# A change to a kernel

A Trainium2 kernel in raw Bass. Each change is traced through the code before it is run; then its result is given, and at the end why.

## The inputs

From the reference program:

~~~python
D_MODEL = 1024
BATCH = 1
SEQ = 256
DEPTH = 1
MEM_LEN = 256
MEM_HEADS = 4
MEM_HEAD_DIM = D_MODEL // MEM_HEADS
A_HEADS = 8
A_HEAD_DIM = 64
A_WIDTH = A_HEADS * A_HEAD_DIM
MOBA_BLOCK = 256
MOBA_TOPK = 3
B_HEADS = 4
B_QK_DIM = 64
B_V_DIM = 2 * B_QK_DIM
B_QK_WIDTH = B_HEADS * 2 * B_QK_DIM
B_WIDTH = B_HEADS * B_V_DIM
MIX_WIDTH = A_WIDTH + B_WIDTH
IN_WIDTH = 3 * A_WIDTH + 2 * B_QK_WIDTH + B_WIDTH
IN_SPLITS = [A_WIDTH, 2 * A_WIDTH, 3 * A_WIDTH, 3 * A_WIDTH + B_QK_WIDTH, 3 * A_WIDTH + 2 * B_QK_WIDTH]
N_ATT_HEADS = A_HEADS + B_HEADS
REL_BUCKETS = 32
REL_MAX_DIST = 128
D_FF = -(-8 * D_MODEL // (3 * 256)) * 256
Q_BLOCK = 128
EPS = 1e-6
NEG_INF = -1e30
DEPTH_2 = 2
HEAD_DIM = 64
ATTN_Q_HEADS = 8
ATTN_KV_HEADS = 2
ATTN_GROUP = ATTN_Q_HEADS // ATTN_KV_HEADS
WINDOW = 128
ATTN_BLOCK = 128
ROPE_THETA = 10000.0
ATTN_WIDTH = ATTN_Q_HEADS * HEAD_DIM
KV_WIDTH = ATTN_KV_HEADS * HEAD_DIM
CONV_WIDTH = D_MODEL // 2
SHORT_CONV_K = 3
GLA_HEADS = 4
def setup_inputs(seed=0):
    out = dict(first_inputs(seed))
    for name, value in second_inputs(seed + 1).items():
        if name != "x":
            out[name + "_2"] = value
    return out
def setup_inputs(seed=0):
    import zlib
    import numpy as np
    out = dict(_drawn_inputs(seed))
    spreads = {}
    factors = {'moba_out_g': 3.037,
     'diff_subln_g': 3.437,
     'cross_norm_g': 8.0,
     'mem_norm_g': 8.0,
     'ffn_norm_g': 3.022,
     'ffn_conv_b_2': 3.083,
     'ple_norm_2': 5.677,
     'hy_q_norm_2': 8.0,
     'hy_k_norm_2': 8.0,
     'gla_gate_bias_2': 2.961,
     'gla_o_norm_2': 3.019,
     'hy_sinks_2': 6.493}
    for name, (base, spread) in spreads.items():
        noise = np.random.default_rng([zlib.crc32(name.encode()), seed]).standard_normal(out[name].shape)
        drawn = base * np.exp(spread * noise) if base else spread * noise
        out[name] = __import__('jax').numpy.asarray(drawn.astype(out[name].dtype))
    for name, factor in factors.items():
        out[name] = (out[name] * factor).astype(out[name].dtype)
    return out
~~~

## The kernel

This version passes the check below. Parts that the changes do not touch are left out, as marked.

~~~python
from contextlib import ExitStack
import math
import numpy as np
import concourse.bass as bass
from concourse import mybir
F32 = mybir.dt.float32
F32R = mybir.dt.float32r
I32 = mybir.dt.int32
U8 = mybir.dt.uint8
ALU = mybir.AluOpType
ACT = mybir.ActivationFunctionType
AX_X = mybir.AxisListType.X
P = 128
T = 256
TT = T // P
DM = 1024
KT = DM // P
FF = 2816
FT = FF // P
U = 3
CHUNK = 16 * P
# ... lines 22 to 44 left out
CONV_COL = N_PARAM
N_CONV = 2 * 3 * 2 * FT
CONVB_COL = CONV_COL + N_CONV
N_PCOLS = CONVB_COL + 2 * 2 * FT
PHASES = [("w_in", 12, 0), ("w_ck", 4, 0), ("w_out", 4, 0), ("w_cq", 4, 0), ("w_cv", 4, 0), ("w_co", 4, 0),
# ... lines 50 to 55 stand in the diff
for _name, _k, _over_k in PHASES:
    FIRST[_name], COUNT[_name], FIRST_OUT[_name] = _c, _k, _o
    _c += _k
    _o += 0 if _over_k else _k
CHUNKS = _c
class Counts:
    def __init__(self, engine):
        self.engine, self.taken, self.sent = engine, {}, {}
        self.per_turn = {}
    def next(self, sem, events=1):
        self.taken[sem] = self.taken.get(sem, 0) + events
        return self.taken[sem]
    def one(self, sem):
        self.sent[sem] = self.sent.get(sem, 0) + 1
        return 1
    def each(self, n, body, peel=3, ahead_of_loop=None):
        def counts():
            return [(d, s, v) for d in (self.taken, self.sent) for s, v in d.items()]
        peel = min(peel, n)
        for j in range(peel):
            before = {(id(d), s): v for d, s, v in counts()}
            body(j, j % U)
        turns = (n - peel) // U
        if turns < 2:
            turns = 0
        if turns:
            start = [(d, s, v, v - before.get((id(d), s), 0)) for d, s, v in counts() if s not in self.per_turn]
            start_turn = {s: self.taken[s] for s in self.per_turn}
            if ahead_of_loop:
                ahead_of_loop()
            with self.engine.Fori(0, turns) as turn:
                for s, v in start_turn.items():
                    self.taken[s] = turn * self.per_turn[s] + v
                for u in range(U):
                    for d, s, v, step in start:
                        if step:
                            d[s] = turn * (U * step) + (v + u * step)
                    body(turn * U + (peel + u), (peel + u) % U)
            for d, s, v, step in start:
                d[s] = v + turns * U * step
            for s, v in start_turn.items():
                self.taken[s] = turns * self.per_turn[s] + v
        for j in range(peel + turns * U, n):
            body(j, j % U)
def program(nc, io, out):
    with ExitStack() as stack:
        place = {"at": (nc.sbuf_base + 31) // 32 * 32}
        def at(name, offset, shape, dtype=F32):
            return nc.alloc_sbuf_tensor_at(name, [P] + shape, dtype, offset=offset)
# ... lines 105 to 110 left out
        w_hi = sb("w_hi", [U, CHUNK], F32R)
        w_lo = sb("w_lo", [U, CHUNK], F32R)
# ... lines 113 to 116 left out
        A, B = (a_hi, a_lo), (b_hi, b_lo)
# ... lines 118 to 133 left out
        both_g = sb("both_g", [KT])
# ... lines 135 to 146 left out
        H = place["at"]
# ... lines 148 to 150 left out
        KB = 1024
# ... lines 152 to 160 left out
        still = at("still", TR + 12 * KB, [T])
        lam_in = at("lam_in", H + 10 * KB, [4, 64])
        lam_mul = at("lam_mul", H + 11 * KB, [2, 64])
        bias_rows = at("bias_rows", H + 24 * KB, [N_DIST])
        onehot = at("onehot", H + 42 * KB, [N_DIST])
        table = at("table", H + 43 * KB + 512, [ATT_HEADS])
        mem_t = at("mem_t", H + 44 * KB, [KT, T])
# ... lines 168 to 176 stand in the diff
        hid = at("hid", TR + 9 * KB, [U, T])
        CONV_T = 2 + T
        conv_in = at("conv_in", TR, [U, 2, CONV_T])
        conv_out = at("conv_out", TR + 6208, [U, 2, T])
        conv_tap = at("conv_tap", B_AT, [U, 2, T])
# ... lines 182 to 228 left out
        G = [stack.enter_context(nc.psum_tensor(f"g{i}", [P, 512], F32)) for i in range(U)]
        D = [stack.enter_context(nc.psum_tensor(f"d{i}", [P, 512], F32)) for i in range(5)]
        STAT = 4
        bias_dram = nc.dram_tensor("bias_dram", (SKEW, ATT_HEADS * N_DIST), F32, kind="Internal").ap()
        def sem(name):
            return stack.enter_context(nc.semaphore(name))
        loaded = [sem(f"loaded{i}") for i in range(U)]
        hi_done, lo_done = sem("hi_done"), sem("lo_done")
        piece_loaded = [sem(f"piece_loaded{i}") for i in range(4)]
        piece_hi, piece_lo, got_table = sem("piece_hi"), sem("piece_lo"), sem("got_table")
        chunk_done, evicted = sem("chunk_done"), sem("evicted")
        full_dve, full_act = sem("full_dve"), sem("full_act")
# ... lines 241 to 246 stand in the diff
        mixed_ready = sem("mixed_ready")
        lam_dots_done, lam_exp_done = sem("lam_dots_done"), sem("lam_exp_done")
        gate_done, act_done, tap_done, conv_done = sem("gate_done"), sem("act_done"), sem("tap_done"), sem("conv_done")
        hid_done, hid_hi_done, hid_split = sem("hid_done"), sem("hid_hi_done"), sem("hid_split")
        p_hi_done, p_split = sem("p_hi_done"), sem("p_split")
        angles_done, rope_done, qk_gained, qk_rotated, sink_done = (
            sem(s) for s in ("angles_done", "rope_done", "qk_gained", "qk_rotated", "sink_done"))
        lr_full, lr_hi_done, lr_split, o_squared = sem("lr_full"), sem("lr_hi_done"), sem("lr_split"), sem("o_squared")
        lr_ready, logit_done, soft_done, decay_done, expo_done, level_ready, gla_scores_done, silu_done = (
            sem(s) for s in ("lr_ready", "logit_done", "soft_done", "decay_done", "expo_done", "level_ready",
                             "gla_scores_done", "silu_done"))
        got_x = [sem(f"got_x{i}") for i in range(KT // 2)]
        got_const, got_par, got_conv, got_mem, got_bias, got_small, got_rope, got_p, got_gla, got_swap, got_kswap = (sem(s) for s in (
            "got_const", "got_par", "got_conv", "got_mem", "got_bias", "got_small", "got_rope", "got_p", "got_gla", "got_swap", "got_kswap"))
        still_ready = sem("still_ready")
        half_done, half_evicted = sem("half_done"), sem("half_evicted")
        hy_eps_done, conv_tapped, x_gained = sem("hy_eps_done"), sem("conv_tapped"), sem("x_gained")
        bias_stored, masked_row, out_stored = sem("bias_stored"), sem("masked_row"), sem("out_stored")
        cleared = sem("cleared")
        act_own, dve_own, pool_own = sem("act_own"), sem("dve_own"), sem("pool_own")
# ... lines 267 to 279 left out
        def tile_at(ap, j):
            return flat(ap)[:, bass.ds(j * T, T)]
        def as_tiles(ap, width=T):
            return ap.rearrange("p (f t) -> p f t", t=width)
        def pair_at(ap, j):
            return as_tiles(flat(ap)[:, bass.ds(j * 2 * T, 2 * T)])
        def right_halves(ap, n):
            return ap.rearrange("p (b x t) -> p b x t", x=2, t=n)[:, :, 1, :]
        def score_bank(b, t):
            return b if t else (STAT, 0)[b]
        def maps_of(b, t):
            return range(b % 2 + 4 * (b // 2), 4 * (b // 2) + (4 if t else 8), 2)
# ... lines 292 to 297 stand in the diff
        def piece(c, i):
            n = CHUNK // PIECES[c]
            return slice(i * n, (i + 1) * n)
        def piece_count(c, i):
            return i + 1 if c == 0 else PIECES[0] + i
        block = stack.enter_context(nc.Block())
        @block.sync
        def _(sp):
            count = Counts(sp)
            def load(c, slot):
                if reused(c):
                    sp.wait_ge(lo_done, c - (U - 1))
                sp.dma_start(raw[:, slot, :], io["weights"][bass.ds(c, 1)].rearrange("o p c -> p (o c)")).then_inc(loaded[slot], 16)
# ... lines 311 to 317 left out
            for i in range(PIECES[0]):
                landed = loaded[0] if i == PIECES[0] - 1 else piece_loaded[i]
                sp.dma_start(raw[:, 0, piece(0, i)], io["weights"][0][:, piece(0, i)]).then_inc(landed, 16)
            sp.dma_start(onehot[0:N_BUCKETS + 1, :], io["onehot"]).then_inc(got_table, 16)
            sp.dma_start(table[0:N_BUCKETS, :], io["rel_bias_table"]).then_inc(got_table, 16)
            for i in range(PIECES[1]):
                landed = loaded[1] if i == PIECES[1] - 1 else piece_loaded[PIECES[0] - 1 + i]
                sp.dma_start(raw[:, 1, piece(1, i)], io["weights"][1][:, piece(1, i)]).then_inc(landed, 16)
# ... lines 326 to 347 left out
            sp.wait_ge(evicted, FIRST_OUT["hy_in"] + 2)
# ... lines 349 to 362 left out
            stream(FIRST["gla_in"], FIRST["down2"])
            sp.dma_start(p_in[:], io["p_t"][1]).then_inc(got_p, 16)
            stream(FIRST["down2"], CHUNKS)
            parts = [slice(0, 2), slice(2, 4), slice(4, 6), slice(6, 7), slice(7, 8)]
            for i, part in enumerate(parts):
                sp.wait_ge(x_gated, len(parts) + i + 1)
                sp.dma_start(out[:, part, :], x[:, part, :]).then_inc(out_stored, 16)
            sp.wait_ge(out_stored, 16 * len(parts))
        @block.tensor
# ... lines 372 to 378 stand in the diff
            def fill(b, last, full, drained):
                if last is not None:
                    last.then_inc(full, 1)
                due[drained] = due.get(drained, 0) + 1
                free_at[b] = (drained, due[drained])
                return free_at[b]
            def mm(out, lhsT, rhs, start=True, stop=True):
                return pe.matmul(out, lhsT, rhs, start=start, stop=stop, skip_group_check=True)
            def turn(out, src, n=P):
                return pe.transpose(out, src, ident[0:n, 0:n])
            def chunk(name, j, jm, moving, fresh=False, between=None, at_k=None):
                c, n = j + FIRST[name], j + FIRST_OUT[name]
                slot, bank = (FIRST[name] + jm) % U, G[(FIRST_OUT[name] + jm) % U]
                pieces = PIECES[c] if isinstance(c, int) and c < len(PIECES) else 1
                if pieces == 1:
# ... lines 394 to 399 stand in the diff
                    elif pieces > 1 and k % (KT // pieces) == 0:
                        pe.wait_ge(piece_lo, piece_count(c, k // (KT // pieces)))
                    if k == at_k:
                        between()
                    if fresh:
                        pe.wait_ge(x_split, count.next(x_split))
                    for f in range(2):
                        cols = slice(k * 2 * P + f * P, k * 2 * P + (f + 1) * P)
                        to = bank[:, f * T:(f + 1) * T]
# ... lines 409 to 411 left out
                last.then_inc(chunk_done, 1)
            def chunk_halves(name, j, moving):
                c, n = j + FIRST[name], j + FIRST_OUT[name]
                slot = c % U
                pe.wait_ge(lo_done, c + 1)
# ... lines 417 to 427 left out
            def chunk_tokens(name, j, x_parts, half, between=None, at_k=None):
                c, n = j + FIRST[name], j + FIRST_OUT[name] - half
                slot = c % U
                pe.wait_ge(lo_done, c + 1)
# ... lines 432 to 443 left out
                last.then_inc(chunk_done, 1)
            def turn_scale(scale, evictions):
# ... lines 446 to 449 left out
                fill(STAT, last, full_dve, drained_dve)
            def chunk_k(name, j, jm, moving, k0):
                c, slot = j + FIRST[name], (FIRST[name] + jm) % U
                first = isinstance(j, int) and j == 0
                final = isinstance(j, int) and j == COUNT[name] - 1
                pe.wait_ge(lo_done, c + 1)
                order = [(h, f) for f in range(KT) for h in range(2)] if final else [(h, f) for h in range(2) for f in range(KT)]
                for h, f in order:
                    if first and h == 0 and f % 2 == 0:
                        acquire(f // 2)
                    to = D[f // 2][:, (f % 2) * T:(f % 2 + 1) * T]
                    cols = slice(h * DM + f * P, h * DM + (f + 1) * P)
                    m_hi, m_lo = (tile_at(m, k0 + h) for m in moving)
# ... lines 463 to 473 stand in the diff
                fill(bank, mm(D[bank][:, 0:T], ones, squares[0][:, 0:T]), full_dve, mean_done)
            def outputs(name, moving):
                def body(j, jm):
                    early = isinstance(j, int)
                    chunk(name, j, jm, moving, fresh=early and j == 0)
                    if early and j == 1:
                        norm_sum()
                count.each(COUNT[name], body)
# ... lines 482 to 484 left out
            for j in range(W_IN_Q):
# ... lines 486 to 489 left out
                if j == 0:
# ... lines 491 to 493 left out
                    fill(0, by_distance, full_act, drained_act)
# ... lines 495 to 499 left out
            def score_tiles(q, key, q0, t):
                keys, per_bank = (t + 1) * P, 2 if t else 4
                for pair in range(0, 4 if t else 2, 2):
                    for b in (pair, pair + 1):
                        acquire(score_bank(b, t))
                    for i in range(per_bank):
                        for b in (pair, pair + 1):
                            m, bank = maps_of(b, t)[i], score_bank(b, t)
                            half = slice((m % 2) * 64, (m % 2) * 64 + 64)
                            last = mm(D[bank][:, i * keys:(i + 1) * keys], q[half, q0 + m // 2, t * P:(t + 1) * P], key(m)[half, 0:keys])
                            if i == per_bank - 1:
                                fill(bank, last, full_dve, drained_dve)
            def weigh_values(heads, values, place_of, per_bank, probs, probs_t):
                turned = {}
                for step in range(heads // 2 + 1):
                    if step < heads // 2:
                        for h in (2 * step, 2 * step + 1):
# ... lines 517 to 520 left out
                            turned[h] = fill(b, last, full_act, drained_act)
                    if step >= 1:
                        pair = (2 * step - 2, 2 * step - 1)
# ... lines 524 to 532 left out
                        if pair[1] % per_bank == per_bank - 1:
                            fill(b, last, full_act, drained_act)
# ... lines 535 to 555 left out
            pe.wait_ge(evicted, COUNT["w_in"])
# ... lines 557 to 571 left out
            for h in range(4):
                pe.wait_ge(evicted, FIRST_OUT["w_cq"] + h + 1)
# ... lines 574 to 578 left out
                fill(h, last, full_dve, drained_dve)
            turned = {}
            def turn_probs(h):
# ... lines 582 to 587 left out
                turned[h] = fill(h % 2, last, full_act, drained_act)
            for j in range(COUNT["w_cv"]):
                chunk_tokens("w_cv", j, B, j % 2, between=lambda: [turn_probs(0), turn_probs(1)], at_k=4 if j == 3 else None)
            for h in range(4):
                b = 2 + h % 2
                pe.wait_ge(*turned[h])
                pe.wait_ge(evicted, FIRST_OUT["w_cv"] + 2 * (h // 2) + 2)
                acquire(b)
                for d in range(2):
                    to, v = D[b][:, d * T:(d + 1) * T], slice((2 * h + d) * P, (2 * h + d + 1) * P)
                    mm(to, mem_v[:, 0, v], probs_t[:, h, 0:T], True, False)
                    last = mm(to, mem_v[:, 1, v], probs_t[:, h, T:2 * T], False, True)
                last.then_inc(full_act, 1)
                free_at[b] = (x_split, count.taken[x_split] + 2 * (h + 1))
                if h < 2:
                    turn_probs(h + 2)
            for j in range(COUNT["w_co"]):
# ... lines 605 to 614 stand in the diff
                if j == 1:
                    norm_sum()
            pe.wait_ge(sq_for_pe, count.next(sq_for_pe, 3))
            acquire(0)
            fill(0, mm(D[0][:, 0:T], half_ones, hy_rot[:, 4, :]), full_dve, mean_done)
            pe.wait_ge(hy_eps_done, 1)
            acquire(3)
            for t in range(TT):
                tokens = slice(t * P, (t + 1) * P)
# ... lines 624 to 627 left out
            pe.wait_ge(evicted, FIRST_OUT["hy_in"] + 3)
# ... lines 629 to 631 left out
            hy_v_turned = fill(1, last, full_act, drained_act)
# ... lines 633 to 640 left out
                chunk("hy_in", j, j % U, A, between=lambda: score_tiles(hy_qk, hy_key, 0, 0), at_k=3 if j == 6 else None)
# ... lines 642 to 646 left out
            def embedding(layer, moving):
                pe.wait_ge(p_split, count.next(p_split))
                chunk_k(f"proj{layer}", 0, 0, (p_hi, p_lo), 0)
                for b in range(4):
                    fill(b, None, None, drained_dve)
# ... lines 652 to 681 left out
            for b in (1, 2):
# ... lines 683 to 686 left out
                fill(b, last, full_dve, drained_dve)
# ... lines 688 to 690 left out
            def gla_level(i):
                if i == 0:
                    pe.wait_ge(evicted, FIRST_OUT["gla_in"] + 4)
                else:
                    pe.wait_ge(level_ready, count.next(level_ready))
                for t in range(TT):
# ... lines 697 to 705 left out
                    fill(b, last, full_dve, drained_dve)
# ... lines 707 to 713 left out
            pe.wait_ge(evicted, FIRST_OUT["gla_in"] + 8)
            pe.wait_ge(gla_scores_done, count.next(gla_scores_done))
            for b in range(4):
# ... lines 717 to 723 left out
                fill(b, last, full_act, drained_act)
# ... lines 725 to 739 left out
        def _(act):
            count = Counts(act)
            count.per_turn = {s: 16 for s in loaded}
            def fn(out, in_, func=ACT.Copy, **kw):
                return act.activation(out, in_, func, **kw)
            def split_hi(c, slot):
# ... lines 746 to 748 left out
                if reused(c):
                    act.wait_ge(chunk_done, c - (U - 1))
                fn(w_hi[:, slot, :], raw[:, slot, :]).then_inc(hi_done, 1)
            def ahead(name, j, jm):
                split_hi(j + (FIRST[name] + AHEAD), (FIRST[name] + jm + AHEAD) % U)
            def out_count(name, j):
                return j + (FIRST_OUT[name] + 1)
            def loop(n, body, peel=3, function=ACT.Copy):
                count.each(n, body, peel, lambda: act.preload_act_table(function))
            def hi_parts(moving, first, src, gains=None):
                for f in range(len(src)):
                    scale = {} if gains is None else {"scale": gains[f]}
                    fn(moving[0][:, first + f, :], src[f], **scale).then_inc(x_hi_done, 1)
            def prep_pair(moving, gain, g0, src, i):
                hi_parts(moving, 2 * i, [src[:, 2 * i + f, :] for f in range(2)], [pcol(gain, g0 + 2 * i + f) for f in range(2)])
                squares(i, src)
            def squares(i, src, to=SQUARES, gain=None):
                to = to[i]
                if gain is None:
                    last = fn(to, flat(src[:, 2 * i:2 * i + 2, :]), ACT.Square)
                else:
# ... lines 770 to 779 stand in the diff
                rough_rstd()
            def rough_rstd(width=T, m=mean_sq, r=rough, preload=True, means=1):
                if preload:
                    act.preload_act_table(ACT.Abs_reciprocal_sqrt)
                act.wait_ge(mean_done, count.next(mean_done, means))
                fn(r[:, 0:width], m[:, 0:width], ACT.Abs_reciprocal_sqrt).then_inc(rough_done, 1)
# ... lines 786 to 790 left out
            def from_bank(out, in_):
                act.wait_ge(full_act, count.next(full_act))
                fn(out, in_).then_inc(drained_act, count.one(drained_act))
# ... lines 794 to 809 left out
            def square_of(att, squared):
                def after(i):
                    fn(sq[:, i, :], flat(att[:, 2 * i:2 * i + 2, :]), ACT.Square).then_inc(squared, 1)
# ... lines 813 to 821 left out
            def piece_to_hi(c, i):
# ... lines 823 to 827 left out
                fn(w_hi[:, c, piece(c, i)], raw[:, c, piece(c, i)]).then_inc(hi_done if last else piece_hi, 1)
# ... lines 829 to 840 left out
            for j in range(1, W_IN_Q):
                if j > 1:
                    ahead("w_in", j, j % U)
                if j == 1:
                    act.wait_ge(lam_dots_done, count.next(lam_dots_done))
                    fn(lam_exp[:], lam_dot[:], ACT.Exp).then_inc(lam_exp_done, 1)
# ... lines 847 to 868 left out
            act.wait_ge(chunk_done, COUNT["w_in"])
# ... lines 870 to 890 left out
                if step >= 1:
                    h = step - 1
                    act.wait_ge(full_act, count.next(full_act))
                    hi_parts(A, 2 * h, [D[2 + h % 2][:, d * T:(d + 1) * T] for d in range(2)])
# ... lines 895 to 908 stand in the diff
                fn(cos_t[:], rope_r[:, 1, :], ACT.Sin).then_inc(rope_done, 1)
            def gated_body(j, jm):
                early = isinstance(j, int)
                if early and j == 0:
                    opening("up0")
                elif not early or j > 1:
                    ahead("up0", j, jm)
                act.wait_ge(gate_done, count.next(gate_done))
                fn(gate_act[:, jm, :], gate_z[:, jm, :], ACT.Silu).then_inc(act_done, 1)
                if not isinstance(j, int) or j >= 1:
# ... lines 919 to 926 stand in the diff
                ahead("hy_in", j, j % U)
            def queries_and_keys(i):
                act.wait_ge(chunk_done, FIRST["hy_in"] + i + 1)
                bank = G[(FIRST_OUT["hy_in"] + i) % U]
                tiles = slice(2 * i, min(2 * i + 2, 5))
                fn(flat(hy_rot[:, tiles, :]), bank[:, 0:(tiles.stop - tiles.start) * T], ACT.Square).then_inc(sq_for_pe, 1)
                for f in range(tiles.start, tiles.stop):
                    gain = pcol("hy_k_norm_2" if f == 4 else "hy_q_norm_2")
# ... lines 935 to 954 left out
            for t, cols in ((1, slice(P, 3 * P)), (0, slice(0, P))):
                act.wait_ge(max_done, count.next(max_done))
                fn(hy_sink[:, t, :], hy_sink[:, t, :], ACT.Exp).then_inc(sink_done, 1)
# ... lines 958 to 963 left out
            act.wait_ge(evicted, out_count("hy_in", 7))
# ... lines 965 to 972 left out
            def conv_ffn(layer, moving, ple_moving):
# ... lines 974 to 976 left out
                def gelu(j, jm):
                    act.wait_ge(conv_done, count.next(conv_done))
                    fn(conv_gelu[:, jm % U, :], conv_out[:, jm % U, 0, :], ACT.Gelu).then_inc(act_done, 1)
                def body(j, jm):
                    early = isinstance(j, int)
                    if early and j == 0:
                        opening(name)
                        ahead(name, 2, 2)
                    elif not early or j > 2:
                        ahead(name, j, jm)
                    act.wait_ge(evicted, out_count(name, j))
                    for f in range(2):
                        fn(conv_out[:, jm, f, :], conv_in[:, jm, f, 2:2 + T], ACT.Identity,
                           scale=column(CONV_COL, (2, 3), f, j), bias=column(CONVB_COL, (0, 1), f, j))
                    for f in range(2):
                        last = fn(conv_tap[:, jm, f, :], conv_in[:, jm, f, 0:T], scale=column(CONV_COL, (0, 3), f, j))
                    last.then_inc(tap_done, 1)
                    if not early or j >= 2:
                        hidden_hi(j - 2, jm + 1, conv_hid)
                    if not early or j >= 1:
                        gelu(j - 1, jm + 2)
                act.wait_ge(got_conv, 16)
                loop(FT, body, 4, ACT.Gelu)
                hidden_hi(FT - 2, (FT - 2) % U, conv_hid)
                ahead(f"down{layer}", 0, 0)
                gelu(FT - 1, (FT - 1) % U)
# ... lines 1003 to 1010 stand in the diff
                rough_rstd()
                act.preload_act_table(ACT.Sigmoid)
                for j in range(COUNT[gate] - 1):
                    act.wait_ge(evicted, out_count(gate, j))
                    fn(flat(ple_sig[:, j % 2, :, :]), flat(ple_z[:, j % 2, :, :]), ACT.Sigmoid).then_inc(act_done, 1)
                    ahead(gate, j + 1, (j + 1) % U)
                    if layer == 1 and j == 1:
                        act.wait_ge(got_gla, count.next(got_gla, 16 * 3))
                        fn(flat(gla_wlr_hi), flat(gla_wlr)).then_inc(lr_hi_done, 1)
# ... lines 1020 to 1022 left out
                for f in range(2):
# ... lines 1024 to 1027 left out
                    fn(ple_sig[:, 1, f, :], ple_z[:, 1, f, :], ACT.Sigmoid).then_inc(act_done, 1)
# ... lines 1029 to 1036 left out
            def decays(i):
                act.wait_ge(decay_done, count.next(decay_done))
                e = flat((gla_e, gla_z)[i % 2])
                fn(e, e, ACT.Exp, scale=1.0 / 16.0).then_inc(expo_done, 1)
# ... lines 1041 to 1045 left out
            fn(flat(gla_e), flat(gla_e), ACT.Exp).then_inc(act_own, count.one(act_own))
            act.wait_ge(act_own, count.sent[act_own])
            fn(flat(gla_e), flat(gla_e), ACT.Ln, bias=ones[:, 0:1]).then_inc(soft_done, 1)
# ... lines 1049 to 1061 left out
            for b in range(4):
                from_bank(flat(gla_o[:, 2 * b:2 * b + 2, :]), D[b][:])
                act.wait_ge(drained_act, count.sent[drained_act])
                fn(head_squares(b), flat(gla_o[:, 2 * b:2 * b + 2, :]), ACT.Square).then_inc(o_squared, 1)
# ... lines 1066 to 1080 left out
        def _(dve):
# ... lines 1082 to 1084 left out
            def add(out, a, b):
                return dve.tensor_tensor(out, a, b, ALU.add)
            def sub(out, a, b):
                return dve.tensor_tensor(out, a, b, ALU.subtract)
            def fused(out, a, scalar, b, op0, op1):
                return dve.scalar_tensor_tensor(out, a, scalar, b, op0, op1)
            def split_lo(c, slot):
# ... lines 1092 to 1094 left out
                sub(w_lo[:, slot, :], raw[:, slot, :], w_hi[:, slot, :].bitcast(F32)).then_inc(lo_done, 1)
            def ahead(name, j, jm):
                split_lo(j + (FIRST[name] + AHEAD), (FIRST[name] + jm + AHEAD) % U)
            def bank_of(name, j, jm):
                dve.wait_ge(chunk_done, j + (FIRST[name] + 1))
                return as_tiles(G[(FIRST_OUT[name] + jm) % U][:])
            def lo_parts(moving, first, src, gains=None):
                for f in range(len(src)):
                    dve.wait_ge(x_hi_done, count.next(x_hi_done))
                    hi, lo = moving[0][:, first + f, :].bitcast(F32), moving[1][:, first + f, :]
                    if gains is None:
                        sub(lo, src[f], hi).then_inc(x_split, 1)
                    else:
                        fused(lo, src[f], gains[f], hi, ALU.mult, ALU.subtract).then_inc(x_split, 1)
            def prep_pair(moving, gain, g0, src, i):
                lo_parts(moving, 2 * i, [src[:, 2 * i + f, :] for f in range(2)], [pcol(gain, g0 + 2 * i + f) for f in range(2)])
            def prep(moving, gain, g0=0, src=x):
                for i in range(KT // 2):
                    prep_pair(moving, gain, g0, src, i)
            def mean(bank, features, width=T, m=mean_sq):
                dve.wait_ge(full_dve, count.next(full_dve))
                dve.tensor_scalar(m[:, 0:width], D[bank][:, 0:width], 1.0 / features, EPS, ALU.mult, ALU.add).then_inc(mean_done, count.one(mean_done))
# ... lines 1117 to 1153 left out
            def residual(name, moving, gain, g0=0, split_first=True):
                for j in range(COUNT[name]):
                    pair = x[:, 2 * j:2 * j + 2, :]
# ... lines 1157 to 1182 left out
            def evict_tokens(name, j, to, scale):
                dve.wait_ge(chunk_done, j + FIRST[name] + 1)
                for t in range(TT):
                    bank = G[(j - 1 + t + FIRST_OUT[name]) % U]
# ... lines 1187 to 1222 left out
            def score_tiles(s, bias, scale=QK_SCALE):
                for t, cols in ((1, TILE1), (0, TILE0)):
                    for b in range(4 if t else 2):
                        maps = maps_of(b, t)
                        dve.wait_ge(full_dve, count.next(full_dve))
                        fused(s[:, maps.start:maps.stop:2, cols], as_tiles(D[score_bank(b, t)][:], (t + 1) * P), scale,
                                        bias(maps, slice(0 if t else P, 2 * P)), ALU.mult, ALU.add).then_inc(drained_dve, count.one(drained_dve))
# ... lines 1230 to 1256 left out
            add(sq[:, 0, :], sq[:, 0, :], sq[:, 1, :]).then_inc(dve_own, count.one(dve_own))
            dve.wait_ge(dve_own, count.sent[dve_own])
            add(sq[:, 0, 0:T], sq[:, 0, 0:T], sq[:, 0, T:2 * T]).then_inc(sq_total, 1)
# ... lines 1260 to 1263 left out
            dve.wait_ge(full_dve, count.next(full_dve))
            dve.tensor_scalar(mean_sq[:, 0:T], D[1][:, 0:T], 1.0 / (4 * P), EPS, ALU.mult, ALU.add).then_inc(dve_own, count.one(dve_own))
            dve.tensor_scalar(mean_sq[:, T:2 * T], D[1][:, T:2 * T], 1.0 / DM, EPS, ALU.mult, ALU.add).then_inc(mean_done, count.one(mean_done))
            for t, cols, width in ((1, TILE1, 2 * P), (0, TILE0, P)):
# ... lines 1268 to 1273 left out
                add(scores[:, 0:4, cols], scores[:, 0::2, cols], scores[:, 1::2, cols]).then_inc(probs_done, 1)
# ... lines 1275 to 1285 left out
            for b, (m, r) in enumerate(((mean_sq, rough), (sq[:, 0, :], sq[:, 1, :]))):
                refine(m, 2 * T, m, r)
                tiles = att_b[:, 2 * b:2 * b + 2, :]
                mul(tiles, tiles, as_tiles(m[:, 0:2 * T])).then_inc(mixed_ready, count.one(mixed_ready))
# ... lines 1290 to 1300 left out
            for b in range(4):
                dve.wait_ge(full_dve, count.next(full_dve))
                dve.tensor_scalar(scores_mem[:, b:8:4, :], as_tiles(D[b][:]), 0.0625, None, ALU.mult).then_inc(drained_dve, count.one(drained_dve))
# ... lines 1304 to 1309 left out
            normalise(scores_mem, 0, slice(0, T), T).then_inc(probs_done, 1)
            for j in (1, 2, 3):
                mem_values(j)
            for h in range(4):
                dve.wait_ge(x_hi_done, count.taken[x_hi_done] + 2)
                lo_parts(A, 2 * h, [D[2 + h % 2][:, d * T:(d + 1) * T] for d in range(2)])
            residual("w_co", B, "ffn_norm_g")
# ... lines 1317 to 1341 stand in the diff
            def rope_angles(i):
                two_pi, magic = 2.0 * math.pi, 1.5 * 2.0 ** 23
                c1 = 6.28125
                c2 = float(np.round((two_pi - c1) * 2.0 ** 21) * 2.0 ** -21)
# ... lines 1346 to 1368 left out
            def gated_hid(j, jm):
                dve.wait_ge(act_done, count.next(act_done))
                dve.wait_ge(evicted, j + (FIRST_OUT["up0"] + 1))
# ... lines 1372 to 1400 left out
            dve.wait_ge(full_dve, count.next(full_dve))
            fused(hy_eps[:], D[2][:, 0:T], 64.0 * EPS / DM, hy_eps[:], ALU.mult, ALU.add).then_inc(hy_eps_done, 1)
# ... lines 1403 to 1406 left out
            dve.tensor_scalar(mean_sq[:, 0:T], mean_sq[:, 0:T], EPS, None, ALU.add).then_inc(mean_done, count.one(mean_done))
# ... lines 1408 to 1414 left out
            mul(hy[:, 5, :], G[(FIRST_OUT["hy_in"] + 2) % U][:, T:2 * T], rstd_mem[:]).then_inc(evicted, count.one(evicted))
# ... lines 1416 to 1418 left out
            dve.wait_ge(full_dve, count.next(full_dve))
            add(hy_kmean[:], D[0][:, 0:T], hy_eps[:]).then_inc(mean_done, count.one(mean_done))
            dve.wait_ge(full_dve, count.next(full_dve))
# ... lines 1422 to 1427 left out
            add(hy_qk[:], hy_cos[:], hy_swap[:]).then_inc(dve_own, count.one(dve_own))
# ... lines 1429 to 1435 left out
            for t, cols in score_tiles(hy_scores, lambda maps, c: over(window[:, c], len(maps)), 1.0):
# ... lines 1437 to 1443 left out
                sub(hy_sink[:, t, :], sinks[:], row_max[:, t, :]).then_inc(max_done, 1)
            hy_evict(5, rstd_mem_sq)
            ahead("hy_in", 6, 0)
            for t, cols, width in ((1, TILE1, 2 * P), (0, TILE0, P)):
                dve.wait_ge(sink_done, count.next(sink_done))
                dve.wait_ge(exp_done, count.next(exp_done))
                add(row_sum[:, t, :], row_sum[:, t, :], hy_sink[:, t, :]).then_inc(dve_own, count.one(dve_own))
# ... lines 1451 to 1492 left out
            def conv_ffn(layer, ple_moving):
# ... lines 1494 to 1508 left out
                def body(j, jm):
                    early = isinstance(j, int)
                    if early and j == 0:
                        opening(name)
                    mul(conv_in[:, jm, :, 2:2 + T], bank_of(name, j, jm), over(rstd[:], 2)).then_inc(evicted, count.one(evicted))
                    if not early or j >= 2:
                        conv_hidden(j - 2, jm + 1)
                    if not early or j >= 3:
                        hidden_lo(j - 3, jm, conv_hid)
                    if not early or j >= 1:
                        taps(j - 1, jm + 2)
                    if early and j == 0:
                        ahead(name, 2, 2)
                    elif not early or j > 2:
                        ahead(name, j, jm)
# ... lines 1524 to 1539 left out
                def finish(j):
                    dve.wait_ge(act_done, count.next(act_done))
                    m, pair = ple_mul[:, j % 2, :, :], x[:, 2 * j:2 * j + 2, :]
# ... lines 1543 to 1556 left out
                def half_evict(f):
# ... lines 1558 to 1561 left out
                    bank = (G[(FIRST_OUT[gate] + 3) % U], D[STAT])[f]
# ... lines 1563 to 1686 left out
            dve.wait_ge(full_dve, count.next(full_dve))
            dve.tensor_copy(gla_s[:, 2, :, :], as_tiles(D[0][:], P)).then_inc(gla_scores_done, 1)
# ... lines 1689 to 1727 left out
            sub(w_lo[:, c % U, first_half], raw[:, c % U, first_half], w_hi[:, c % U, first_half].bitcast(F32)).then_inc(dve_own, count.one(dve_own))
# ... lines 1729 to 1735 left out
            sub(w_lo[:, c % U, second_half], raw[:, c % U, second_half], w_hi[:, c % U, second_half].bitcast(F32)).then_inc(lo_done, 1)
# ... lines 1737 to 1739 left out
        def _(pool):
# ... lines 1741 to 1768 left out
def layout(inputs):
# ... lines 1770 to 1772 left out
    def over_outputs(w):
        return w.reshape(KT, P, -1, 2 * P).transpose(2, 1, 0, 3).reshape(-1, P, CHUNK)
    def over_tokens(w):
        return w.reshape(2, KT // 2, P, -1, 4 * P).transpose(3, 0, 2, 1, 4).reshape(-1, P, CHUNK)
    def with_values(w, first, last):
        return np.concatenate([over_outputs(w[:, :first]), over_tokens(w[:, first:last]), over_outputs(w[:, last:])])
    def gate_and_up(gate, up):
        both = np.stack([gate.reshape(KT, P, FT, P), up.reshape(KT, P, FT, P)], axis=3)
# ... lines 1781 to 1786 stand in the diff
        "w_in": np.concatenate([with_values(a["w_in"][0][:, :DM * 3 // 2], DM, DM * 3 // 2),
# ... lines 1788 to 1800 stand in the diff
    vectors = [np.concatenate([a[name].reshape(-1)] * (2 if name in twice else 1)).reshape(-1, P) for name, _ in PARAMS]
    vectors += [a["ffn_conv_w_2"].reshape(-1, P), a["ffn_conv_b_2"].reshape(-1, P)]
    moved = {
        "weights": np.concatenate([weights[name] for name, _, _ in PHASES]),
        "par": np.concatenate(vectors).T, "x_t": features_first(a["x"][0]), "mem_t": features_first(a["mem"][0]),
        "p_t": np.stack([features_first(v[0]) for v in a["p_2"]]),
        "gla_w_lr": gla_w[:, low_rank:low_rank + 16].reshape(KT, P, 16).transpose(1, 0, 2)}
# ... lines 1808 to 1821 left out
~~~

## The check

Each version is built for the chip and then run in the instruction-level simulator with its race detector on. The run must end, and the outputs must be finite and agree with the reference within bounds. A version can fail by a data race, a semaphore race, a deadlock, NaN or inf, wrong values, a read of memory that it has not written, or a refusal by the build. The simulator fills memory that was never written with NaN and refuses most reads of bytes that still belong to an earlier tile.

## Change 1, to the kernel above

~~~diff
--- before.py
+++ after.py
@@ -50,6 +50,7 @@
           ("up0", FT, 0), ("down0", FT // 2, 1), ("hy_in", 9, 0), ("hy_out", 4, 0), ("up1", FT, 0),
           ("down1", FT // 2, 1), ("proj1", 1, 1), ("gate1", 4, 0), ("gla_in", 12, 0), ("gla_out", 4, 0),
           ("up2", FT, 0), ("down2", FT // 2, 1), ("proj2", 1, 1), ("gate2", 4, 0)]
+AFTER_DOWN = {"down0": "hy_in", "down1": "gate1", "down2": "gate2"}
 W_IN_Q = 6
 FIRST, COUNT, FIRST_OUT = {}, {}, {}
 _c = _o = 0
@@ -168,9 +169,8 @@
         q_mem = at("q_mem", H + 24 * KB, [KT, T])
         C = (at("c_hi", H + 32 * KB, [KT, T], F32R), at("c_lo", H + 44 * KB, [KT, T], F32R))
         scores_mem = at("scores_mem", H + 32 * KB, [8, T])
-        hid_hi = at("hid_hi", H, [FT, T], F32R)
+        hid_both = at("hid_both", H, [FT * 2 * T], F32R)
         gain_sq = at("gain_sq", H + 26 * KB, [4, 2 * T])
-        hid_lo = at("hid_lo", H + 22 * KB, [FT, T], F32R)
         gate_z = at("gate_z", TR, [U, T])
         up_z = at("up_z", TR + 3 * KB, [U, T])
         gate_act = at("gate_act", TR + 6 * KB, [U, T])
@@ -241,6 +241,7 @@
         drained_dve, drained_act = sem("drained_dve"), sem("drained_act")
         x_ready, x_gated = sem("x_ready"), sem("x_gated")
         x_hi_done, x_split = sem("x_hi_done"), sem("x_split")
+        low_added = sem("low_added")
         sq_done, sq_total, sq_for_pe, att_squared = sem("sq_done"), sem("sq_total"), sem("sq_for_pe"), sem("att_squared")
         mean_done, rough_done = sem("mean_done"), sem("rough_done")
         max_done, exp_done, probs_done = sem("max_done"), sem("exp_done"), sem("probs_done")
@@ -292,6 +293,12 @@
         restart = flat(gla_w[0])
         def head_squares(b):
             return sq[:, b, :] if b < 2 else flat(gla_w[1])[:, (b - 2) * 2 * T:(b - 1) * 2 * T]
+        def hid_at(part, k):
+            return hid_both[:, bass.ds(k * (2 * T) + part * T, T)]
+        def down_bank(name, f):
+            if f < KT // 2:
+                return D[f]
+            return D[STAT] if f == KT - 1 else G[(FIRST_OUT[AFTER_DOWN[name]] + f - KT // 2) % U]
         TURN_BANKS = (0, 1, STAT)
         SQUARES = [sq_sum[:], sq[:, 0, :], sq[:, 1, :], newton[:]]
         GAIN_SQUARES = [gain_sq[:, i, :] for i in range(KT // 2)]
@@ -372,7 +379,7 @@
         def _(pe):
             count = Counts(pe)
             due = {}
-            free_at = {}
+            free_at, ring_free_at = {}, {}
             def acquire(b):
                 if b in free_at:
                     pe.wait_ge(*free_at[b])
@@ -394,6 +401,9 @@
                     pe.wait_ge(lo_done, c + 1)
                 if reused(n):
                     pe.wait_ge(evicted, n - (U - 1))
+                ring = (FIRST_OUT[name] + jm) % U
+                if ring in ring_free_at:
+                    pe.wait_ge(x_ready, ring_free_at.pop(ring))
                 for k in range(KT):
                     if pieces > 1 and k == KT - KT // pieces:
                         pe.wait_ge(lo_done, c + 1)
@@ -463,11 +473,42 @@
                     mm(to, w_hi[:, slot, cols], m_hi, first and h == 0 and f % 2 == 0, False)
                     mm(to, w_hi[:, slot, cols], m_lo, False, False)
                     last = mm(to, w_lo[:, slot, cols], m_hi, False, final and h == 1)
-                    if final and h == 1 and f in (1, 3, 5) and name[:4] == "down":
-                        fill(f // 2, last, full_dve, x_ready)
                 last.then_inc(chunk_done, 1)
-                if final and name[:4] == "down":
-                    fill(3, None, None, x_ready)
+            def down_chunk(name, j):
+                c, after = j + FIRST[name], AFTER_DOWN[name]
+                units = [divmod(u, FT) for u in range(4 * j, 4 * j + 4)]
+                new = sum(half == 0 for half, _ in units)
+                if new:
+                    pe.wait_ge(hid_split, count.next(hid_split, new))
+                pe.wait_ge(lo_done, c + 1)
+                for half in range(units[0][0], units[-1][0] + 1):
+                    for o in range(KT // 2):
+                        f = half * (KT // 2) + o
+                        bank = down_bank(name, f)
+                        for u, (of_half, k) in enumerate(units):
+                            if of_half != half:
+                                continue
+                            if k == 0 and half == 0:
+                                acquire(o)
+                            elif k == 0 and f == KT - 1:
+                                acquire(STAT)
+                            elif k == 0:
+                                pe.wait_ge(evicted, FIRST_OUT[after])
+                            cols = slice(u * 4 * P + o * P, u * 4 * P + (o + 1) * P)
+                            mm(bank[:], w_hi[:, c % U, cols], hid_both[:, k * 2 * T:(k + 1) * 2 * T], k == 0, False)
+                            last = mm(bank[:, 0:T], w_lo[:, c % U, cols], hid_at(0, k), False, k == FT - 1)
+                        if k == FT - 1:
+                            if f < KT - 1:
+                                last.then_inc(full_dve, 1)
+                            if f % 2 == 0:
+                                due[x_ready] = due.get(x_ready, 0) + 1
+                            if f < KT // 2:
+                                free_at[o] = (x_ready, due[x_ready])
+                            elif f == KT - 1:
+                                free_at[STAT] = (x_ready, due[x_ready])
+                            else:
+                                ring_free_at[(FIRST_OUT[after] + o) % U] = due[x_ready]
+                last.then_inc(chunk_done, 1)
             def norm_sum(squares=SQUARES, bank=STAT):
                 pe.wait_ge(sq_total, count.next(sq_total))
                 acquire(bank)
@@ -605,10 +646,8 @@
                 chunk("w_co", j, j % U, A, fresh=j == 0)
             def ffn(layer, moving):
                 outputs(f"up{layer}", moving)
-                def body(j, jm):
-                    pe.wait_ge(hid_split, count.next(hid_split, 2))
-                    chunk_k(f"down{layer}", j, jm, (hid_hi, hid_lo), j * 2)
-                count.each(COUNT[f"down{layer}"], body)
+                for j in range(COUNT[f"down{layer}"]):
+                    down_chunk(f"down{layer}", j)
             ffn(0, B)
             for j in range(4):
                 chunk("hy_in", j, j % U, A, fresh=j == 0, between=lambda: norm_sum(GAIN_SQUARES, 2), at_k=3 if j == 2 else None)
@@ -770,10 +809,6 @@
                     for f in range(2):
                         last = fn(to[:, f * T:(f + 1) * T], src[:, 2 * i + f, :], ACT.Square, scale=pcol(gain, 2 * i + f))
                 last.then_inc(sq_done, 1)
-            def prep(ready, moving, gain, g0=0):
-                for i in range(KT // 2):
-                    act.wait_ge(ready, count.next(ready))
-                    prep_pair(moving, gain, g0, x, i)
             def opening(name):
                 ahead(name, 0, 0)
                 ahead(name, 1, 1)
@@ -895,14 +930,20 @@
             residual("w_co", B, "ffn_norm_g")
             def hidden_hi(j, jm, ring):
                 act.wait_ge(hid_done, count.next(hid_done))
-                fn(tile_at(hid_hi, j), ring[:, jm % U, :]).then_inc(hid_hi_done, 1)
-            def down(layer, first=0, between=None):
+                fn(hid_at(0, j), ring[:, jm % U, :]).then_inc(hid_hi_done, 1)
+            def down(layer, moving, gain, g0=0, first=0, between=None):
                 name = f"down{layer}"
-                def body(j, jm):
-                    ahead(name, j + first, jm + first)
-                    if between and isinstance(j, int) and j == 2:
+                def next_pair(i):
+                    act.wait_ge(x_ready, count.next(x_ready))
+                    prep_pair(moving, gain, g0, x, i)
+                for j in range(first, COUNT[name]):
+                    ahead(name, j, j % U)
+                    if between and j == 2:
                         between()
-                loop(COUNT[name] - first, body)
+                    if j in (6, 7):
+                        next_pair(j - 6)
+                next_pair(2)
+                next_pair(3)
             def rope_tables():
                 act.wait_ge(angles_done, 1)
                 fn(sin_t[:], rope_r[:, 0, :], ACT.Sin)
@@ -919,8 +960,7 @@
                     hidden_hi(j - 1, jm + 2, hid)
             loop(FT, gated_body, 3, ACT.Silu)
             hidden_hi(FT - 1, (FT - 1) % U, hid)
-            down(0, between=rope_tables)
-            prep(x_ready, A, both_g)
+            down(0, A, both_g, between=rope_tables)
             for i in range(KT // 2):
                 squares(i, x, GAIN_SQUARES, "final_norm_g")
             def hy_ahead(j):
@@ -1003,8 +1043,7 @@
                 hidden_hi(FT - 1, (FT - 1) % U, conv_hid)
                 act.wait_ge(got_p, count.next(got_p, 16))
                 fn(flat(p_hi), flat(p_in)).then_inc(p_hi_done, 1)
-                down(layer, 1)
-                prep(x_ready, ple_moving, "ple_norm_2", (layer - 1) * KT)
+                down(layer, ple_moving, "ple_norm_2", (layer - 1) * KT, 1)
                 ahead(f"proj{layer}", 0, 0)
                 gate = f"gate{layer}"
                 ahead(gate, 0, 0)
@@ -1317,25 +1356,38 @@
             def hidden_lo(j, jm, ring):
                 dve.wait_ge(hid_hi_done, count.next(hid_hi_done))
                 dve.wait_ge(hid_done, count.sent[hid_done])
-                sub(tile_at(hid_lo, j), ring[:, jm % U, :], tile_at(hid_hi, j).bitcast(F32)).then_inc(hid_split, 1)
+                sub(hid_at(1, j), ring[:, jm % U, :], hid_at(0, j).bitcast(F32)).then_inc(hid_split, 1)
             def down(layer, moving, gain, g0=0, between=None, first=0):
                 name = f"down{layer}"
-                def body(j, jm):
-                    ahead(name, j + first, jm + first)
-                    if between and isinstance(j, int) and j < 2:
+                def next_pair(i):
+                    for f in (2 * i, 2 * i + 1):
+                        if f < KT - 1:
+                            dve.wait_ge(full_dve, count.next(full_dve))
+                        else:
+                            dve.wait_ge(chunk_done, FIRST[name] + COUNT[name])
+                        add(x[:, f, :], x[:, f, :], down_bank(name, f)[:, 0:T]).then_inc(dve_own, count.one(dve_own))
+                    for f in (2 * i, 2 * i + 1):
+                        dve.wait_ge(dve_own, count.sent[dve_own] - (2 * i + 1 - f))
+                        last = add(x[:, f, :], x[:, f, :], down_bank(name, f)[:, T:2 * T])
+                        if f == 2 * i:
+                            last.then_inc(low_added, count.one(low_added))
+                    last.then_inc(x_ready, count.one(x_ready))
+                def next_lo(i):
+                    dve.wait_ge(low_added, count.sent[low_added])
+                    prep_pair(moving, gain, g0, x, i)
+                for j in range(first, COUNT[name] - 1):
+                    ahead(name, j, j % U)
+                    if between and j < 2:
                         between(j)
-                count.each(COUNT[name] - first - 1, body)
-                for b in range(4):
-                    if b < 3:
-                        dve.wait_ge(full_dve, count.next(full_dve))
-                    else:
-                        dve.wait_ge(chunk_done, FIRST[name] + COUNT[name])
-                    pair = x[:, 2 * b:2 * b + 2, :]
-                    add(pair, pair, as_tiles(D[b][:])).then_inc(x_ready, count.one(x_ready))
-                    if b > 0:
-                        prep_pair(moving, gain, g0, x, b - 1)
+                    if j in (5, 6):
+                        next_pair(j - 5)
+                    if j in (6, 7):
+                        next_lo(j - 6)
+                next_pair(2)
+                next_pair(3)
+                next_lo(2)
                 dve.wait_ge(x_ready, count.sent[x_ready])
-                prep_pair(moving, gain, g0, x, 3)
+                next_lo(3)
                 ahead(name, COUNT[name] - 1, (COUNT[name] - 1) % U)
                 add_squares(0, KT // 2)
                 halve_squares()
@@ -1781,6 +1833,9 @@
         return both.transpose(2, 1, 0, 3, 4).reshape(-1, P, CHUNK)
     def over_k(w):
         return w.reshape(-1, 2, P, DM).transpose(0, 2, 1, 3).reshape(-1, P, CHUNK)
+    def over_k_halves(w):
+        units = w.reshape(FT, P, 2, 4 * P).transpose(2, 0, 1, 3).reshape(-1, 4, P, 4 * P)
+        return units.transpose(0, 2, 1, 3).reshape(-1, P, CHUNK)
     up2, gla_w = a["ffn_w_up_2"], a["gla_w_in_2"][0]
     low_rank = 2 * DM
     weights = {
@@ -1788,13 +1843,13 @@
                                 with_values(a["w_in"][0][:, DM * 3 // 2:], DM, DM * 3 // 2)]),
         "w_ck": over_outputs(a["w_ck"][0]), "w_cv": over_tokens(a["w_cv"][0]),
         "w_out": over_outputs(a["w_out"][0]), "w_cq": over_outputs(a["w_cq"][0]), "w_co": over_outputs(a["w_co"][0]),
-        "up0": gate_and_up(a["w_gate"][0], a["w_up"][0]), "down0": over_k(a["w_down"][0]),
+        "up0": gate_and_up(a["w_gate"][0], a["w_up"][0]), "down0": over_k_halves(a["w_down"][0]),
         "hy_in": over_outputs(a["hy_w_in_2"][0]), "hy_out": over_outputs(a["hy_w_out_2"][0]),
         "gla_in": with_values(np.concatenate([gla_w[:, :low_rank], gla_w[:, low_rank + 16:]], axis=1), DM, 2 * DM),
         "gla_out": over_outputs(a["gla_w_out_2"][0])}
     for i in range(2):
         weights[f"up{i + 1}"] = gate_and_up(up2[i][:, :FF], up2[i][:, FF:])
-        weights[f"down{i + 1}"] = over_k(a["ffn_w_down_2"][i])
+        weights[f"down{i + 1}"] = over_k_halves(a["ffn_w_down_2"][i])
         weights[f"proj{i + 1}"] = over_k(a["ple_w_proj_2"][i])
         weights[f"gate{i + 1}"] = over_outputs(a["ple_w_gate_2"][i])
     twice = ("hy_q_norm_2", "hy_k_norm_2")
~~~

### Trace

1. The hunks, in order.
- `AFTER_DOWN` maps each down phase to the output phase that follows it.
- `hid_hi` and `hid_lo` become one `hid_both` of 22 * 512 fp32 at H.
- A semaphore `low_added` is added.
- `hid_at` and `down_bank` are added. Features 0..3 use D[0..3], 4..6 use the three G banks, and 7 uses D[STAT].
- PE gains `ring_free_at`, and `chunk` waits on `x_ready` through it.
- `chunk_k` loses its down branches. `down_chunk` is added, signalling `full_dve`, `chunk_done`, `x_ready` dues and bank releases. `ffn` calls it in an unrolled loop.
- ACT: `prep` is removed and `down` takes over its pairs, with `next_pair` at j = 6, 7 and after the loop.
- DVE: `down` gains `next_pair` at j = 5, 6 and `next_lo` at j = 6, 7, with the rest after the loop.
- Host layout: `over_k_halves` for the three down weights.

2. Space and layout of `hid_both`. It holds 22 * 512 * 4 = 45056 bytes = 44 KB, from H to H + 44 KB. The old pair covered H..22 KB and 22..44 KB, the same extent. `mem_t` begins at H + 44 KB, so it is not reached. `hid_at(0, j)` is columns 512j..512j+255 and `hid_at(1, j)` the next 256. ACT writes the first with `fn(hid_at(0, j), ...)` and DVE writes the second with `sub(hid_at(1, j), ...)`, then `hid_split`. `gain_sq` at H + 26 KB is written only after ACT's `down`, whose last pair waits for the fourth `x_ready`. Closed.

3. Weight layout. `reshape(FT, P, 2, 4 * P).transpose(2, 0, 1, 3)` gives half, k, partition, 512 columns. Groups of 4 units then fill 2048 columns per partition, and 44 units give 11 chunks, which equals `FT // 2`. PE reads `u * 4 * P + o * P`, that is, unit u and output o of its half. The two agree.

4. Matmul legality. The moving operand `hid_both[:, k*512:(k+1)*512]` has 512 columns, and the output is one full 512-fp32 bank. The Trainium skill's PSUM page allows one matmul output of at most one bank. With `k == 0` as start, each bank's first matmul clears the bits over the whole bank. The low-weight product then accumulates into columns 0..255. Each feature has its own bank, so no open group is cleared by another. Closed.

5. `hid_split` counting. For j = 0..4 all four units are in half 0, so `new` is 4 each time, 20 in all. For j = 5 the units are divmod(20..23, 22) = (0,20), (0,21), (1,0), (1,1), so `new` = 2 and the total is 22 = FT. For j = 6..10 `new` = 0. The counts agree.

6. Acquisition. Half 0 takes D[0..3] at j = 0 through `acquire(o)`. Half 1 starts at j = 5: f = 4, 5, 6 wait `evicted` at `FIRST_OUT[after]`, which covers every earlier output because down and proj add nothing to `FIRST_OUT`. f = 7 acquires STAT, last recorded with `mean_done` from `norm_sum`. DVE produces both before entering `down`. Closed.

7. Completion signals in `down_chunk`. The question is whether `if k == FT - 1:` is true when each half ends. The test stands at the indentation of `for u, (of_half, k) in enumerate(units):`, so it runs after that loop and reads whatever k the loop left. The `continue` under `if of_half != half:` skips the body, but k has already been assigned.
- j = 0: units (0,0)..(0,3); k ends at 3. No signal.
- j = 4: units (0,16)..(0,19); k ends at 19. No signal.
- j = 5, half 0: k goes 20, 21 with matmuls, then 0 and 1 through `continue`. After the loop k = 1, so 1 == 21 is false for o = 0, 1, 2, 3.
- j = 5, half 1: k ends at 1. No signal, as intended.
- j = 10: units (1,18)..(1,21); k ends at 21. The signal fires for f = 4, 5, 6 and the dues are set.

Hence half 0 never executes `last.then_inc(full_dve, 1)` and never records `free_at[0..3]`. `down_chunk` raises `full_dve` three times instead of seven, and not before chunk 10.

8. What DVE waits for. In `down`, at j = 5, after `ahead(name, 5, ...)`, it calls `next_pair(0)`. For f = 0 this executes `dve.wait_ge(full_dve, count.next(full_dve))`, one above everything consumed so far. Could an earlier or foreign `full_dve` increment meet it? The previous ones belong to consumers counted one by one, the last printed being `norm_sum`'s fill for the up phase, read by `mean`. Between there and chunk 10 PE issues only `down_chunk`, with no other fill. DVE therefore stops at f = 0 until chunk 10 of down0 reaches half 1's end.

9. Can PE reach chunk 10 meanwhile? `pe.wait_ge(lo_done, c + 1)` needs DVE's `split_lo` for that chunk. DVE has executed `ahead` only through j = 5, reaching chunk 5 + AHEAD. The definition of AHEAD is in left-out lines. The opening splits and the three slots (`chunk_done, c - (U - 1)`, U = 3) bound it: the split for chunk c needs chunk c - 3 finished, and in `opening` `ahead(name, 0)` precedes the evictions of its own phase. A lead of five, needed for chunk 10, does not fit three slots. DVE's remaining `ahead` calls for j = 6..9 all stand behind the blocked wait.
PE thus stops before chunk 10 at `lo_done`, DVE waits for `full_dve`, which only PE's chunk 10 can raise, and ACT at j = 6 waits on `x_ready`, which DVE cannot raise. The cycle is closed. Even if chunk 10 were reached, three increments would not meet seven waits.

10. Remaining places. On DVE, the high-part adds carry `dve_own`; the second adds wait `dve_own` sent - 1 and sent, and the first of them raises `low_added`. `next_lo` waits `low_added`; the second tile's add is covered for pairs 0 to 2 by a wait following a later pair, and for pair 3 by the `x_ready` wait. ACT's `x_ready` takes four per phase, which matches DVE's four. `ring_free_at` is popped by the first `chunk` to use each G bank. These would be in order if step 7's signal fired.

11. Earlier failures. Up to chunk 5 of down0 the new accesses are the interleaved hid writes and the matmuls into banks acquired in step 6; no race or unwritten read shows there. The missing `full_dve` for features 0..3 is fixed at trace time and holds on every schedule. The forecast is a hang in the first down phase: DVE at `next_pair(0)`, PE at `lo_done`.

Verdict before the run: it deadlocks (chance of passing: 3 in 100).

### Result

The version deadlocked.

~~~text
DeadlockException: Deadlock detected!
simulate(): machine quiescent with 55 timeline(s) still parked — deadlock:
  core 0 I-10161: parked on SemWait { wait: SyncWait { sync_type: semaphore, id: 119, ant_name: Some("x_gated"), wait_mode: sem_ge_imm, wait_value: Some(1), wait_reg: None }, receive_overhead_ns: 35 }
  core 0 I-10186: parked on SemWait { wait: SyncWait { sync_type: semaphore, id: 104, ant_name: Some("lo_done"), wait_mode: sem_ge_reg, wait_value: None, wait_reg: Some("SP_tmp_255") }, receive_overhead_ns: 0 }
  core 0 I-2859: parked on SemWait { wait: SyncWait { sync_type: semaphore, id: 104, ant_name: Some("lo_done"), wait_mode: sem_ge_imm, wait_value: Some(63), wait_reg: None }, receive_overhead_ns: 29 }
[cut]
~~~

## Trying a fix

Step 7 found the fault: the leaked k. The message's wait for lo_done 63 is down0 chunk 8, because FIRST["down0"] is 54. DVE, parked in next_pair(0) as in step 8, never splits it. The test must ask whether the current half's last unit lies in units.

~~~diff
--- before.py
+++ after.py
@@ -498,5 +498,5 @@
                             mm(bank[:], w_hi[:, c % U, cols], hid_both[:, k * 2 * T:(k + 1) * 2 * T], k == 0, False)
                             last = mm(bank[:, 0:T], w_lo[:, c % U, cols], hid_at(0, k), False, k == FT - 1)
-                        if k == FT - 1:
+                        if (half, FT - 1) in units:
                             if f < KT - 1:
                                 last.then_inc(full_dve, 1)
~~~

Chunk 5 now signals features 0 to 3 and chunk 10 signals 4 to 6, so seven full_dve increments meet seven waits; four x_ready dues meet four increments. The inner loop still leaves the right matmul in last. The overlap of the next phase's preparation with chunks 6 to 10 runs for the first time, and left-out aliases of the square buffers or moving tiles are the main remaining risk. Chance of passing: 83 in 100.

The patched version passed the check.

The passing run confirms that the once hidden waits and accesses behind the stop hold in the simulator; the patched version was not run on a chip. The patch cures the fault and gives up nothing of the change. One reading in the cause is firmer than its ground: "DVE, parked in next_pair(0) as in step 8, never splits it" rests on left-out AHEAD, likely two.

## Why change 1 failed

The deciding rule comes from the code: a Python loop variable keeps its last assigned value, whether the body skipped that item or not. Before the change, `chunk_k` tested `f in (1, 3, 5)` inside the loop, directly after the matmul that it signalled, and nothing was skipped there. A chip would hang too (not run), since the program lacks the increments.

The trace in hindsight. The forecast was right, by the true cause: step 7 decided it, with steps 8 and 9 closing the cycle.

Two statements were false. Step 8 says that between `norm_sum`'s fill and chunk 10 "PE issues only `down_chunk`"; `norm_sum` runs after up chunk j = 1, so PE also issues the remaining up chunks. These raise `chunk_done` and not `full_dve`, so the conclusion of step 8 stands.

The other is in step 10: "the second tile's add is covered for pairs 0 to 2 by a wait following a later pair". Pair 1 is not: `next_lo(1)` runs at j = 7, before `next_pair(2)`, and `low_added` sent is still 2. What covers it is `x_hi_done`, which ACT raises after waiting `x_ready` for that pair.

Step 9 could not fix the chunk at which PE stops, because AHEAD is left out; a stop at j = 8 fits a lead of two. The passing run of the patched version clears the remaining accesses of step 10 in the simulator.

To carry over. When a signal after an unrolled Python loop tests the loop variable, evaluate that variable for a trip whose last items are skipped by `continue`, here the chunk that straddles the two halves.
